# A change to a kernel

A Trainium2 kernel in raw Bass. Each change is traced through the code before it is run; then its result is given, and at the end why.

## The inputs

From the reference program:

~~~python
D_MODEL = 1024
BATCH = 1
SEQ = 256
DEPTH = 2
N_META = 16
DEEPNORM_ALPHA = (2 * DEPTH) ** 0.25
DEEPNORM_BETA = (8 * DEPTH) ** -0.25
LN_EPS = 1e-5
RG_WIDTH = 1344
RG_BLOCKS = 8
RG_BLOCK_W = RG_WIDTH // RG_BLOCKS
RG_CONV_W = 4
RG_C = 8.0
GLA_HEADS = 4
GLA_DK = D_MODEL // 2 // GLA_HEADS
GLA_DV = D_MODEL // GLA_HEADS
GLA_QK = GLA_HEADS * GLA_DK
GLA_VD = GLA_HEADS * GLA_DV
GLA_RANK = 16
GLA_TAU = 16.0
GLA_CHUNK = 64
GLA_PAD = (-N_META) % GLA_CHUNK
D_FF = 3584
N_EXPERTS = 8
TOP_K = 2
N_REC = (DEPTH + 1) // 2
N_GLA = DEPTH // 2
DEPTH_2 = 1
CHUNK = 64
Q_BLOCK = 128
EPS = 1e-6
MLA_HEADS = 8
MLA_NOPE = 64
MLA_ROPE = 32
MLA_QK = MLA_NOPE + MLA_ROPE
MLA_V = 64
MLA_Q_LORA = 384
MLA_KV_LORA = 256
ROPE_THETA = 10000.0
DIFF_HEADS = 4
DIFF_HEAD_DIM = 64
DIFF_V = 2 * DIFF_HEAD_DIM
REL_BUCKETS = 32
REL_MAX_DIST = 128
MIX_WIDTH = MLA_HEADS * MLA_V + DIFF_HEADS * DIFF_V
IN_WIDTH = sum(IN_WIDTHS)
IN_SPLITS = np.cumsum(IN_WIDTHS)[:-1].tolist()
N_GROUPS = 4
def setup_inputs(seed=0):
    out = dict(first_inputs(seed))
    for name, value in second_inputs(seed + 1).items():
        if name != "x":
            out[name + "_2"] = value
    return out
def setup_inputs(seed=0):
    import zlib
    import numpy as np
    out = dict(_drawn_inputs(seed))
    spreads = {}
    factors = {'rg_b_gates': 8.0,
     'gla_b_gate': 3.771,
     'gla_norm_g': 8.0,
     'b_ada_2': 2.726,
     'norm1_g_2': 6.603,
     'mla_cq_g_2': 8.0,
     'mla_ckv_g_2': 8.0,
     'mla_q_g_2': 8.0,
     'mla_k_g_2': 8.0,
     'diff_q_g_2': 8.0,
     'diff_k_g_2': 8.0,
     'lambda_q1_2': 8.0,
     'lambda_k1_2': 7.549,
     'lambda_q2_2': 8.0,
     'lambda_k2_2': 5.703,
     'diff_subln_g_2': 4.345,
     'norm2_g_2': 2.77,
     'b_rg_2': 7.099,
     'b_re_2': 8.0}
    for name, (base, spread) in spreads.items():
        noise = np.random.default_rng([zlib.crc32(name.encode()), seed]).standard_normal(out[name].shape)
        drawn = base * np.exp(spread * noise) if base else spread * noise
        out[name] = __import__('jax').numpy.asarray(drawn.astype(out[name].dtype))
    for name, factor in factors.items():
        out[name] = (out[name] * factor).astype(out[name].dtype)
    return out
~~~

## The kernel

This version passes the check below. Parts that the changes do not touch are left out, as marked.

~~~python
from contextlib import ExitStack
import math
import numpy as np
import concourse.bass as bass
from concourse import mybir
F32 = mybir.dt.float32
F32R = mybir.dt.float32r
I32 = mybir.dt.int32
U32 = mybir.dt.uint32
ALU = mybir.AluOpType
ACT = mybir.ActivationFunctionType
AX = mybir.AxisListType
# ... lines 13 to 15 left out
T = 272
# ... lines 17 to 29 left out
C_ID, C_CM, C_SM, C_AM, C_IF, C_UP, C_IO, C_END = 0, 128, 256, 528, 912, 928, 1056, 1312
# ... lines 31 to 48 left out
    def up(self, *keys, by=1):
        self.n += by
        for key in keys:
            self.value[key] = self.n
        return by
    def label(self, key):
        self.value[key] = self.n
    def at(self, *key):
        return 1 if Sig.counting else self.value[key]
# ... lines 58 to 63 left out
    def take(self, e, *key):
        while self.back[self.turn] is None:
            self.turn = (self.turn + 1) % 8
        i = self.turn
        self.turn = (i + 1) % 8
        for sig, *mark in self.back[i]:
            e.wait_ge(sig.s, sig.at(*mark))
        self.back[i] = None
        assert not Sig.counting or key not in self.of, key
        self.of[key] = i
        return self.ps[i]
    def give(self, key, *backs):
        self.back[self.of[key]] = backs
# ... lines 77 to 91 left out
    def add(self, key, rows, n, pieces, split=True, zero=False):
# ... lines 93 to 98 left out
        for sig in (*self.raw, *((self.hi, self.lo) if self.hi is not None else ())):
            sig.n = 0
def build(nc, d, out):
    ctx = ExitStack()
    sem = lambda name: ctx.enter_context(nc.semaphore(name))
    sb = lambda name, shape, dt=F32: ctx.enter_context(nc.sbuf_tensor(name, shape, dt))
    pe, act, dve, pool = (Sig(sem(f"s_{n}_done")) for n in ("pe", "act", "dve", "pool"))
    bank = Banks([ctx.enter_context(nc.psum_tensor(f"ps{i}", [128, 512], F32)) for i in range(8)])
# ... lines 107 to 111 left out
    with ExitStack() as own:
        right = lambda name, shape, dt=F32: own.enter_context(nc.sbuf_tensor(name, shape, dt, side="right"))
# ... lines 114 to 120 left out
    right = lambda name, shape, dt=F32: ctx.enter_context(nc.sbuf_tensor(name, shape, dt, side="right"))
    xg = right("xg", [128, 8, T])
# ... lines 123 to 125 left out
    lnt = sb("lnt", [128, 2048])
# ... lines 127 to 140 left out
    modc = sb("modc", [128, 48])
    row1 = sb("row1", [128, 512])
    flags = sb("flags", [128, 2], I32)
    idn = cst[:, C_ID:C_ID + 128]
# ... lines 145 to 197 left out
    def plan_first(S, key):
        w_in, w_out = d["moe_w_in"][0], d["moe_w_out"][0]
        def chunk(x, u, nm, gi, j):
            if nm == "d":
                part = lambda v: w_out[bass.ds(v, 1), 256 * j:256 * j + 256, :].rearrange("e (p k) n -> p (e k) n", p=128)
                m = 2
            else:
                o, n = GROUPS[gi]
                o, m = o + (3584 if nm == "u" else 0), 2048 // n
                part = lambda v: w_in[bass.ds(v, 1), 128 * m * j:128 * m * j + 128 * m, o:o + n].rearrange("e (k p) n -> p (e k) n", p=128)
# ... lines 208 to 236 left out
    R2 = Stream([Sig(sem(f"s_ring{i}_in")) for i in range(NRING)], None, None, pe, "second")
# ... lines 238 to 253 left out
    main.pe, main.act, main.dve, main.S, main.bank = pe, act, dve, R1, bank
    second = Main()
    second.pe, second.act, second.dve, second.S, second.bank = pe, act, dve, R2, bank
    ROUNDS1, ROUNDS2 = ("m1b", "m1c", "m1d"), ("m2b", "m2c", "m2d")
    again1, again2 = Again("m1", NRING1, plan_first, ROUNDS1), Again("m2", NRING, plan_pairs, ROUNDS2)
    at = [0]
# ... lines 260 to 264 left out
    def ph(name, shape, dt=F32):
        return phase_ctx[0].enter_context(nc.sbuf_tensor(f"{name}_{at[0]}", shape, dt))
# ... lines 267 to 300 left out
    bias = sb("bias", [128, 4, 384])
    pf = sb("pf", [128, 2])
    w1 = dict(hh=ph("hh", [128, 2, 1024], F32R), hl=ph("hl", [128, 2, 1024], F32R), ahm=ph("ahm", [128, 28, 128]),
# ... lines 304 to 306 left out
              yol=ph("yol", [128, 512], F32R), rk=ph("rk", [128, 2, 16]), one=ph("one", [128, 128]), cnt=ph("cnt", [128, 2]))
# ... lines 308 to 314 left out
    relt = lnt[:, 1024:2048]
# ... lines 316 to 319 left out
    rel, stp, pkb = relt[:, 0:384], relt[:, 384:768], relt[:, 768:1024].bitcast(I32)
    i2 = lnt[:, 0:512].bitcast(I32).rearrange("p (a n) -> p a n", a=2)
# ... lines 322 to 327 stand in the diff
    kk = ph("kk", [128, 2, 768])
    cq = ph("cq", [128, 2, 5, 256], F32R)
    qk0 = ph("qk0", [128, 2, 4, 256])
# ... lines 331 to 336 left out
    ones = ph("ones", [128, 128])
    gc = ph("gc", [128, 2, 8])
    gqk = ph("gqk", [128, 4])
    r4 = ph("r4", [128, 4])
    rq = ph("rq", [128, 2, 2, 8])
# ... lines 342 to 347 stand in the diff
              gs=ph("gs", [128, 3]), yh=ph("yh", [128, 1024], F32R), yl=ph("yl", [128, 1024], F32R), y=ph("y", [128, 2, 1024]),
              rk=ph("rk", [128, 2, 16]), one=ph("one", [128, 128]), cnt=ph("cnt", [128, 2]))
    more = ph("more", [128, 2, CW])
    br = ph("br", [128, 20])
    g2t = lnt[:, 0:1024]
# ... lines 353 to 369 left out
    def split_hi(e, S, s):
# ... lines 371 to 377 left out
        e.activation(whi[0:rows, s % NSPL, 0:n], raw[0:rows, i % NRAW, 0:n], ACT.Copy).then_inc(S.hi.s, S.hi.up((s,)))
# ... lines 379 to 408 left out
    def act_turn(e, key, tiles, nk, hi, gain=None, shift=None, tmp=None):
        c0, c1 = min(c for _, _, c in tiles), max(c + n for _, n, c in tiles)
        for k in range(nk):
            p, o = bank(key, k)[:, c0:c1], hi[:, k, c0:c1]
            if shift is not None:
                x = tmp[:, k % 2, 0:c1 - c0]
                if k % 2:
# ... lines 416 to 418 left out
                    e.activation(x, p, ACT.Identity, bias=shift(k), scale=gain(k)).then_inc(act.s, act.up())
# ... lines 420 to 422 left out
                e.activation(o, x, ACT.Copy).then_inc(act.s, act.up((key, "hi", k)))
                continue
            e.wait_ge(pe.s, pe.at(key, "T", k))
            if gain is not None and gain(k) is not None:
                e.activation(o, p, ACT.Copy, scale=gain(k)).then_inc(act.s, act.up((key, "hi", k)))
            else:
                e.activation(o, p, ACT.Copy).then_inc(act.s, act.up((key, "hi", k)))
    def dve_turn(e, key, tiles, nk, hi, lo, gain=None, shift=None, tmp=None):
# ... lines 431 to 460 left out
        for key in keys:
# ... lines 462 to 489 left out
    def act_modulation(e, j0, n):
        def columns(j):
            e.wait_ge(pe.s, pe.at("adac", j))
            for i in range(2):
                ins = e.activation(modc[:, 2 * j + i:2 * j + i + 1], bank("adac", j)[:, i:i + 1], ACT.Identity,
                                   bias=colA[:, 64 + 2 * j + i:65 + 2 * j + i])
                ins.then_inc(act.s, act.up(("ada_col", j)))
        for j in range(j0, j0 + n):
# ... lines 498 to 500 left out
            e.activation(ada_row[j % 2], bank("ada", j)[:, 0:256], ACT.Copy).then_inc(act.s, act.up(("ada_row", j)))
# ... lines 502 to 506 left out
    def dve_ln(e, key, tiles, ready, s, n_split, sums=True):
# ... lines 508 to 535 left out
    def act_ln(e, key):
        e.wait_ge(dve.s, dve.at(key, "stat"))
        e.activation(h[:, 0, :], h[:, 0, :], ACT.Identity, bias=rs[:, 0, 0:1], scale=rs[:, 1, 0:1]).then_inc(act.s, act.up((key, "norm")))
    def pool_ln(e, i, *after):
        sig = landed[f"ln{i}"]
        for s, *mark in after:
            e.wait_ge(s.s, s.at(*mark))
        e.dma_start(lng, d["ln_gain"][i // 2, i % 2:i % 2 + 1, :].partition_broadcast(128)).then_inc(sig.s, sig.up(by=16))
        e.dma_start(lnb, d["ln_bias"][i // 2, i % 2:i % 2 + 1, :].partition_broadcast(128)).then_inc(sig.s, sig.up(("all",), by=16))
# ... lines 545 to 568 left out
    def pool_setup(e):
        sig = landed["vec"]
        for o, n, s in ((0, 4, d["rg_conv_w"][0]), (4, 1, d["rg_conv_b"]), (5, 2, d["rg_b_gates"][0]), (7, 1, d["rg_lambda"])):
            e.dma_start(vec[o:o + n, :], s).then_inc(sig.s, sig.up(("all",), by=16))
        sig = landed["row"]
        for a, z, s in ((0, 32, d["ln_gain"].rearrange("i j (k p) -> (i j k) p", p=128)),
                        (32, 64, d["ln_bias"].rearrange("i j (k p) -> (i j k) p", p=128)),
                        (64, 112, flat8(d["b_ada_2"])), (112, 120, flat8(d["norm1_g_2"])), (120, 128, flat8(d["c_2"]))):
            e.dma_start(rowA[a:z, :], s).then_inc(sig.s, sig.up(by=16))
# ... lines 578 to 702 left out
    def act_rg(e):
# ... lines 704 to 725 left out
        for j in range(4):
# ... lines 727 to 731 left out
            for m in range(3 * j, 3 * j + 3):
                for g in range(2):
                    e.wait_ge(pe.s, pe.at("gt", m, g))
                    e.activation((R, I)[g][:, m, :], bank("gt", m, g)[0:112, 0:T], ACT.Sigmoid,
                                 bias=vT[:, m, 5 + g:6 + g]).then_inc(act.s, act.up(("gate", m, g)))
# ... lines 737 to 943 left out
    def pe_chan(e, key, j, first=None):
# ... lines 945 to 952 left out
    def pe_tokm(e, key, j, tiles, n, tx=None):
# ... lines 954 to 962 left out
    def pe_rows_out(e, key, acc, tiles, tx, between=(None,) * 4):
# ... lines 964 to 1064 left out
        e.activation(fl(E1), fl(E1), ACT.Ln, bias=1.0).then_inc(act.s, act.up(("ln1p",)))
        e.wait_ge(dve.s, dve.at("dec"))
        e.activation(fl(E1), fl(lg), ACT.Exp, scale=1.0 / 16).then_inc(act.s, act.up(("E1",)))
        e.activation(fl(E2), fl(lg), ACT.Exp, scale=-1.0 / 16).then_inc(act.s, act.up(("E2",)))
        e.activation(fl(E3), fl(bb), ACT.Exp, scale=1.0 / 16).then_inc(act.s, act.up(("E3",)))
        e.wait_ge(dve.s, dve.at("dec2"))
        e.activation(fl(E4), fl(lg), ACT.Exp, scale=1.0 / 16).then_inc(act.s, act.up(("E4",)))
# ... lines 1072 to 1078 left out
        for key, tiles, dst, f in (("gv", TILES, vt, ACT.Copy), ("gr", XTILES, rt, ACT.Silu)):
# ... lines 1080 to 1214 left out
        up = cst[:, C_UP:C_UP + 128]
# ... lines 1216 to 1229 left out
        for sig in (C.pe, C.act, C.dve):
# ... lines 1231 to 1252 left out
        for i, ((key, x, _, _, _, u), _, _, pieces, _, _) in enumerate(C.S.chunks):
# ... lines 1254 to 1278 left out
        key, rank, back, number, many = (srt[:, i, :] for i in range(5))
# ... lines 1280 to 1317 left out
    def pe_first(e, C, key, w, extra=None):
        bk = C.bank
# ... lines 1320 to 1338 left out
        def part(x, i):
# ... lines 1340 to 1382 left out
        def up(x, before):
            for i in range(4):
                e.wait_ge(C.act.s, C.act.at(key, "part", x, i))
            a = xg1[:, x % 2]
            step = 0
            for gi, (o, n) in enumerate(GROUPS):
                for nm in "gu":
                    ps_ = [bk.take(e, key, nm, x, gi, b) for b in range(n // 512)]
                    po = bk.take(e, key, nm + "o", x, gi)
                    for j in range(n // 256):
                        m = 2048 // n
                        both = pair_weights(e, C, SLOTS1, (key, x, nm, gi, j), m)
                        for k in range(m):
                            kk_ = m * j + k
                            for b in range(n // 512):
                                for v in range(2):
                                    e.matmul(ps_[b][64 * v:64 * v + 64, :], a[:, kk_, 64 * v:64 * v + 64],
                                             both[v][:, k, 512 * b:512 * b + 512], start=kk_ == 0, stop=kk_ == 7)
                        for k in range(m):
                            kk_ = m * j + k
                            for c in range(4):
                                ins = e.matmul(po[32 * c:32 * c + 32, 0:n // 4], a[:, kk_, 128:160], quarter(both[0][:, k, :], n, c),
                                               start=kk_ == 0, stop=kk_ == 7)
                        ins.then_inc(C.pe.s, C.pe.up(*pair_used(C, (key, x, nm, gi, j)), (key, nm, x, gi)))
                        step += 1
                        if step == 2 and before >= 0:
                            scatter(before)
                        if x + 1 < NP1 and step == 10:
                            choose_sel(x + 1)
                        if x + 1 < NP1 and 11 <= step < 15:
                            part(x + 1, step - 11)
                        if gi and nm == "g" and j == 0:
                            turn(x, gi - 1)
                        if extra is not None:
                            extra(e, x, step)
                    for b in range(n // 512):
                        bk.give((key, nm, x, gi, b), (C.act, key, "silu", x, gi, b) if nm == "g" else (C.dve, key, "mul", x, gi, b))
                    bk.give((key, nm + "o", x, gi), (C.act, key, "siluo", x, gi) if nm == "g" else (C.dve, key, "mulo", x, gi))
# ... lines 1421 to 1453 left out
    def act_first(e, C, key, w, extra=None):
        bk = C.bank
# ... lines 1456 to 1463 left out
        def part(x, i):
# ... lines 1465 to 1481 left out
        def up(x):
            step = 0
            for gi, (o, n) in enumerate(GROUPS):
                for nm in "gu":
                    for j in range(n // 256):
                        step += 1
                        if x + 1 < NP1 and step == 10:
                            choose_sel(x + 1)
                        if x + 1 < NP1 and 11 <= step < 15:
                            part(x + 1, step - 11)
                        if gi and nm == "g" and j == 0:
                            turn(x, gi - 1)
                        if extra is not None:
                            extra(e, x, step)
                    if nm == "g":
                        e.wait_ge(C.pe.s, C.pe.at(key, "g", x, gi))
                        for b in range(n // 512):
                            if gi or x:
                                y_, g_ = (x, gi - 1) if gi else (x - 1, 3)
                                e.wait_ge(C.pe.s, C.pe.at(key, "turno", y_, g_))
                            e.activation(w["sgm"][:, b, :], bk(key, "g", x, gi, b)[:, :], ACT.Silu).then_inc(
                                C.act.s, C.act.up((key, "silu", x, gi, b)))
                        e.activation(w["sgo"][:, 0:n // 4], bk(key, "go", x, gi)[:, 0:n // 4], ACT.Silu).then_inc(
                            C.act.s, C.act.up((key, "siluo", x, gi)))
        def down(x):
# ... lines 1507 to 1511 left out
            for q in range(2):
                e.activation(w["yh"][:, 512 * q:512 * q + 512], bk(key, "D", x, q)[:, :], ACT.Copy,
                             scale=w["gs"][:, x % 2, 0:1]).then_inc(C.act.s, C.act.up((key, "yh", x, q)))
# ... lines 1515 to 1522 left out
    def dve_first(e, C, key, w, r, extra=None):
        bk = C.bank
# ... lines 1525 to 1545 left out
        def up(x):
            step = 0
            for gi, (o, n) in enumerate(GROUPS):
                for nm in "gu":
                    for j in range(n // 256):
                        step += 1
                        if step == 2 and x:
                            gather_out(x - 1)
                        if extra is not None:
                            extra(e, x, step)
                e.wait_ge(C.pe.s, C.pe.at(key, "u", x, gi))
                for b in range(n // 512):
                    g = w["sgm"][:, b, :]
                    e.wait_ge(C.act.s, C.act.at(key, "silu", x, gi, b))
                    e.tensor_tensor(g, g, bk(key, "u", x, gi, b)[:, :], ALU.mult).then_inc(C.dve.s, C.dve.up((key, "mul", x, gi, b)))
                g = w["sgo"][:, 0:n // 4]
                e.wait_ge(C.act.s, C.act.at(key, "siluo", x, gi))
                e.tensor_tensor(g, g, bk(key, "uo", x, gi)[:, 0:n // 4], ALU.mult).then_inc(C.dve.s, C.dve.up((key, "mulo", x, gi)))
            choose(x + 2)
# ... lines 1565 to 1581 left out
        C = again1
# ... lines 1583 to 1600 left out
    def act_moe_parts(e, key, hh, src):
        for t in range(2):
            e.activation(hh(t), src(t), ACT.Copy).then_inc(act.s, act.up((key, "hh", t)))
# ... lines 1604 to 1652 left out
    def pe_route1(e):
        pe_router(e, "m1", 8, "rw1", "x4")
        e.wait_ge(dve.s, dve.at("m1", "one"))
# ... lines 1656 to 1665 left out
    def dve_route1(e):
# ... lines 1667 to 1669 left out
        e.memset(w1["one"][:, :], 1.0).then_inc(dve.s, dve.up(("m1", "one")))
# ... lines 1671 to 1678 left out
    def pool_route1(e):
# ... lines 1680 to 1682 left out
        for t in range(2):
            sig = landed[f"pos{t}"]
# ... lines 1685 to 1709 left out
        for i, (_, bk) in enumerate(STEPS):
# ... lines 1711 to 1713 left out
    def pool_rel(e):
        e.wait_ge(landed["relb"].s, landed["relb"].at("all"))
        e.wait_ge(dve.s, dve.at("dl"))
        for hh in range(4):
            e.wait_ge(pool.s, pool.n)
            e.tensor_scalar(bias[:, hh, :], cst[:, C_AM:C_AM + 384], rb[:, 60 + hh:61 + hh], None, ALU.add).then_inc(pool.s, pool.up())
            for i, (th, _) in enumerate(STEPS):
# ... lines 1721 to 1723 left out
                e.tensor_tensor(bias[:, hh, :], bias[:, hh, :], stp[:, :], ALU.add).then_inc(pool.s, pool.up())
# ... lines 1725 to 1728 left out
    def pe_pairs(e, C, key, w, extra=None):
        bk = C.bank
# ... lines 1731 to 1743 left out
        def part(x, q):
# ... lines 1745 to 1750 left out
            ins.then_inc(C.pe.s, C.pe.up((key, "part", x, q)))
# ... lines 1752 to 1767 left out
        def up(x, before):
            e.wait_ge(C.act.s, C.act.at(key, "part", x, 1))
            u = 128 * (x % 2)
            step = 0
            for nm in "gu":
                p = bk.take(e, key, nm, x)
                for kh in range(2):
                    both = pair_weights(e, C, SLOTS, (key, x, nm, kh), 4)
                    for k in range(4):
                        kk_ = 4 * kh + k
                        for v in range(2):
                            ins = e.matmul(p[64 * v:64 * v + 64, :], xg[:, kk_, u + 64 * v:u + 64 * v + 64], both[v][:, k, :],
                                           start=kk_ == 0, stop=kk_ == 7)
                    ins.then_inc(C.pe.s, C.pe.up(*pair_used(C, (key, x, nm, kh)), (key, nm, x)))
                    step += 1
                    if step == 1 and x + 1 < NP:
                        choose_sel(x + 1)
                    if step == 2 and before >= 0:
                        scatter(before)
                    if step in (2, 3) and x + 1 < NP:
                        part(x + 1, step - 2)
                    if extra is not None:
                        extra(e, x, step)
                bk.give((key, nm, x), (C.act, key, "silu", x) if nm == "g" else (C.dve, key, "mul", x))
# ... lines 1792 to 1809 left out
        part(0, 0)
        part(0, 1)
# ... lines 1812 to 1822 left out
    def act_pairs(e, C, key, w, extra=None):
        bk = C.bank
        def choose_sel(x):
# ... lines 1826 to 1830 left out
            e.activation(w["selT"][:, x % 3].rearrange("p t n -> p (t n)"), p[:, 0:256], ACT.Copy).then_inc(C.act.s, C.act.up())
            e.activation(w["gs"][:, x % 3:x % 3 + 1], p[:, 256:257], ACT.Copy).then_inc(C.act.s, C.act.up((key, "gs", x)))
# ... lines 1833 to 1840 stand in the diff
                e.wait_ge(C.pe.s, C.pe.at(key, "D", x - 2))
            e.activation(w["ah"][:, x % 2].rearrange("p k n -> p (k n)"), bk(key, "turn", x)[:, :], ACT.Copy).then_inc(
                C.act.s, C.act.up((key, "ah", x)))
        def up(x):
            for step in range(1, 5):
                if step == 1 and x + 1 < NP:
                    choose_sel(x + 1)
                if step == 2:
                    e.wait_ge(C.pe.s, C.pe.at(key, "g", x))
                    if x >= 2:
                        e.wait_ge(C.pe.s, C.pe.at(key, "turn", x - 2))
                    e.activation(w["sg"][:, x % 2, :], bk(key, "g", x)[:, :], ACT.Silu).then_inc(C.act.s, C.act.up((key, "silu", x)))
                if step in (2, 3) and x + 1 < NP:
                    part(x + 1, step - 2)
                if extra is not None:
                    extra(e, x, step)
        def down(x):
# ... lines 1858 to 1863 left out
            for q in range(2):
                e.activation(w["yh"][:, 512 * q:512 * q + 512], bk(key, "D", x, q)[:, :], ACT.Copy,
                             scale=w["gs"][:, x % 3:x % 3 + 1]).then_inc(C.act.s, C.act.up((key, "yh", x, q)))
# ... lines 1867 to 1875 left out
    def dve_pairs(e, C, key, w, r, extra=None):
        bk = C.bank
        def choose(x):
            if x >= NP:
                return
            if x >= 2:
                e.wait_ge(C.pe.s, C.pe.at(key, "part", x - 2, 1))
            for t in range(2):
                for u in range(2):
                    e.tensor_scalar(w["sel"][:, x % 2, t, 64 * u:64 * u + 64], cst[:, C_IO + CAP * r:C_IO + CAP * r + CAP],
                                    w["rk"][:, t, 2 * x + u:2 * x + u + 1], masks[:, t, 2 * x + u:2 * x + u + 1],
                                    ALU.is_equal, ALU.mult).then_inc(C.dve.s, C.dve.up((key, "sel", x)))
        def up(x):
            for step in range(1, 5):
                if step == 4:
                    g = w["sg"][:, x % 2, :]
                    e.wait_ge(C.act.s, C.act.at(key, "silu", x))
                    e.wait_ge(C.pe.s, C.pe.at(key, "u", x))
                    e.tensor_tensor(g, g, bk(key, "u", x)[:, :], ALU.mult).then_inc(C.dve.s, C.dve.up((key, "mul", x)))
                if extra is not None:
                    extra(e, x, step)
            choose(x + 2)
        def down(x):
            for q in range(2):
                o = slice(512 * q, 512 * q + 512)
                e.wait_ge(C.act.s, C.act.at(key, "yh", x, q))
                e.scalar_tensor_tensor(w["yl"][:, o], bk(key, "D", x, q)[:, :], w["gs"][:, x % 3:x % 3 + 1],
                                       w["yh"][:, o].bitcast(F32), ALU.mult, ALU.subtract).then_inc(C.dve.s, C.dve.up((key, "yl", x, q)))
        choose(0)
        choose(1)
        up(0)
        for x in range(NP):
            if x + 1 < NP:
                up(x + 1)
            down(x)
        e.wait_ge(C.pe.s, C.pe.at(key, "scat", NP - 1))
        for t in range(2):
            for q in range(2):
                o = w["y"][:, t, 512 * q:512 * q + 512]
                p = bk(key, "Y", t, q)[:, :]
                if r == 0:
                    ins = e.tensor_copy(o, p)
                else:
                    ins = e.tensor_tensor(o, o, p, ALU.add)
                ins.then_inc(C.dve.s, C.dve.up((key, "out")))
    def pairs_again(e, engine):
        C = again2
        wait_every(e, main, "round_m2")
        e.wait_ge(pool.s, pool.at("round_m2"))
        with e.If(e.value_load(flags[0:1, 1:2], min_val=0, max_val=1) != 0):
            if engine == "sp":
                load_ring(e, C, SLOTS, False)
            for r, key in enumerate(ROUNDS2):
# ... lines 1929 to 1931 left out
                elif engine == "act":
                    act_pairs(e, C, key, w2)
                    C.act.label(("end",))
                elif engine == "dve":
                    if r:
                        e.wait_ge(C.dve.s, C.dve.n)
                    dve_pairs(e, C, key, w2, r + 1)
# ... lines 1939 to 1941 left out
    src_n = lambda t, k: hn[:, t, 128 * k:128 * k + 128]
# ... lines 1943 to 1950 left out
    d_sq = [a[:, 0:1024].rearrange("p (t g n) -> p t g n", t=2, g=8) for a in (sq, hn.rearrange("p t n -> p (t n)"))]
    o2 = hn
    dq, dk, dv = pj[:, :, 672:1184], pj[:, :, 1184:1696], pj[:, :, 1696:2208]
    QK = [qk0, lnt[:, :].rearrange("p (a u n) -> p a u n", a=2, u=4)]
    SX = [a.rearrange("p (u n) -> p u n", u=4) for a in (Sx0[:, :], qq.rearrange("p t n -> p (t n)"))]
    PT = [a.rearrange("p (u m n) -> p u m n", u=4, m=3) for a in (sq[:, :], kk.rearrange("p t n -> p (t n)"))]
# ... lines 1957 to 1969 stand in the diff
        for o, n, s in ((0, 32, d["mla_q_g_2"][:, 64:96]), (32, 32, d["mla_k_g_2"][:, 64:96]), (64, 64, d["lambda_q1_2"]),
# ... lines 1971 to 1976 stand in the diff
                act.s, act.up((key, "sum")))
        e.wait_ge(dve.s, dve.at(key, "root"))
        e.activation(hn[:, 0, :], h[:, 0, :], ACT.Copy, scale=rs[:, 1, 0:1]).then_inc(act.s, act.up((key, "hn")))
    def dve_mean_sq(e, key):
        e.wait_ge(act.s, act.at(key, "sum"))
# ... lines 1982 to 1984 left out
        e.tensor_scalar(hn[:, 1, :], h[:, 1, :], rs[:, 1, 1:2], None, ALU.mult).then_inc(dve.s, dve.up((key, "hn")))
    def act_tokm(e, key, j, tiles, s, dst, f=ACT.Copy):
# ... lines 1987 to 1992 left out
    def pe_heads(e, B):
        w = 96 if B < 2 else 128
        qs, ks = (qq, kk) if B < 2 else (dq, dk)
        for u in range(4 if B < 2 else 2):
            hh = 4 * B + u if B < 2 else 2 * (B - 2) + u
            p = bank.take(e, "heads", B, u)
            for t in range(2):
                e.transpose(p[0:w, 128 * t:128 * t + 128], qs[:, t, w * hh:w * hh + w], idn)
                ins = e.transpose(p[0:w, 256 + 128 * t:384 + 128 * t], ks[:, t, w * hh:w * hh + w], idn)
            ins.then_inc(pe.s, pe.up(("heads", B, u)))
# ... lines 2003 to 2008 stand in the diff
            e.wait_ge(pe.s, pe.at("scores", B - 2, 3))
        for u in range(4 if B < 2 else 2):
            p = bank("heads", B, u)
            e.wait_ge(pe.s, pe.at("heads", B, u))
            e.activation(QK[i][0:n, 0, u, :], p[0:n, 0:256], ACT.Copy, scale=g).then_inc(act.s, act.up())
            e.activation(QK[i][0:n, 1, u, :], p[0:n, 256:512], ACT.Copy).then_inc(act.s, act.up(("heads", B, u)))
# ... lines 2015 to 2023 left out
    def dve_scores(e, B):
# ... lines 2025 to 2027 left out
        if B == 2:
            e.wait_ge(pool.s, pool.at("bias"))
        for u in range(4):
            hh = 4 * B + u if B < 2 else 4 * (B - 2) + u
            bm = cst[:, C_AM:C_AM + 384] if B < 2 else bias[:, hh // 2, :]
# ... lines 2033 to 2037 left out
        for t, (a, z) in enumerate(HALVES):
            e.tensor_reduce(S4[:, t, 0, :], x[:, :, a:z], AX.X, ALU.max, negate=True).then_inc(dve.s, dve.up(("max", B)))
# ... lines 2040 to 2054 left out
    def act_probs(e, B):
        if B >= 2:
            e.wait_ge(pe.s, pe.at("values", B - 2))
        e.wait_ge(dve.s, dve.at("norm"))
        for u in (0, 2):
            e.wait_ge(pe.s, pe.at("probs", B, u))
            e.activation(PT[B % 2][:, u].rearrange("p m q -> p (m q)"), bank("probs", B, u)[:, 0:384], ACT.Copy).then_inc(
                act.s, act.up(("probs", B, u)))
    def dve_probs(e, B):
        if B >= 2:
            e.wait_ge(pe.s, pe.at("values", B - 2))
# ... lines 2066 to 2069 left out
    def pe_values(e, B):
        bk = [bank.take(e, "values", B, t) for t in range(2)]
# ... lines 2072 to 2086 left out
        ins.then_inc(pe.s, pe.up(("values", B)))
        for t in range(2):
            bank.give(("values", B, t), (dve, "values", B, t))
    def dve_values(e, B):
# ... lines 2091 to 2098 left out
        e.wait_ge(pe.s, pe.at("values", B))
        for t in range(2):
            p = bank("values", B, t)[:, 0:4 * w].rearrange("p (u n) -> p u n", u=4)
            r = S4[:, t, 1, :].unsqueeze(2).to_broadcast([128, 4, w])
            o = o2[:, t, 256 * B:256 * B + 256]
            e.wait_ge(dve.s, dve.n)
            if B < 2:
                e.tensor_tensor(o.rearrange("p (u n) -> p u n", u=4), p, r, ALU.mult).then_inc(dve.s, dve.up(("values", B, t)))
            else:
                f = dq[:, t, :].rearrange("p (u n) -> p u n", u=4)
                e.tensor_tensor(f, p, r, ALU.mult).then_inc(dve.s, dve.up(("values", B, t)))
# ... lines 2110 to 2121 stand in the diff
        for q in range(2):
# ... lines 2123 to 2139 stand in the diff
        e.wait_ge(dve.s, dve.at("cq", "lo", 4))
        for j in range(2):
# ... lines 2142 to 2178 left out
        pe_turn(e, "x6", src_n, QTILES, 8)
        acc = {(t, q): bank.take(e, "wo", t, q) for t, _, _ in QTILES for q in range(2)}
        for j in range(4):
            wh, wl = (w.rearrange("p (i n) -> p i n", i=2) for w in weights(e, M, ("wo", j)))
            for i in range(2):
                k = 2 * j + i
                e.wait_ge(dve.s, dve.at("x6", "lo", k))
                for t, n, cc in QTILES:
                    for q in range(2):
# ... lines 2188 to 2204 stand in the diff
        split_hi(e, M, s + 1)
        act_turn(e, "x5", QTILES, 8, xh, gain_x2, shift_x2, tmpT)
# ... lines 2207 to 2211 left out
        for i, (o, n) in enumerate(((0, 384), (384, 256))):
            for t in range(2):
                e.wait_ge(act.s, act.n)
                e.activation(Sx0[:, 0:n], pj[:, t, o:o + n], ACT.Square, scale=n ** -0.5,
# ... lines 2216 to 2228 left out
        for j in range(2):
            for t in range(2):
                e.wait_ge(pe.s, pe.at("uq", j, t))
                e.activation(qq[:, t, 384 * j:384 * j + 384], bank("uq", j, t)[:, 0:384], ACT.Copy, scale=r4[:, t:t + 1]).then_inc(
# ... lines 2233 to 2235 left out
        for t in range(2):
            for q in range(2):
                pv = bank("ukv", t, q)[:, :].rearrange("p (h n) -> p h n", n=128)
                e.wait_ge(pe.s, pe.at("ukv", t, q))
                e.activation(k4[t][:, 4 * q:4 * q + 4, 0:64], pv[:, :, 0:64], ACT.Copy, scale=r4[:, 2 + t:3 + t]).then_inc(
# ... lines 2241 to 2269 left out
        e.activation(od2, od, ACT.Square).then_inc(act.s, act.up(("osq",)))
        act_turn(e, "x6", QTILES, 8, xh, gain_o)
# ... lines 2272 to 2282 stand in the diff
        f = [rot[:, 4 * m + i, :, :] for i in range(4)]
        if len(shape) == 4:
            f = [a.unsqueeze(2).to_broadcast(shape) for a in f]
# ... lines 2286 to 2293 left out
    def dve_head_rms(e, key, n, m, extra, dst):
# ... lines 2295 to 2298 left out
        e.tensor_reduce(r0, s, AX.X, ALU.add).then_inc(dve.s, dve.up())
        if extra is not None:
            e.wait_ge(dve.s, dve.n)
            e.tensor_tensor(r0, r0, extra.unsqueeze(2).to_broadcast([128, 2, 8]), ALU.add).then_inc(dve.s, dve.up())
# ... lines 2303 to 2305 left out
    def dve_angles(e):
# ... lines 2307 to 2330 left out
        for m in range(2):
            g1_, g2_ = (gbr2[:, 32 * m + 16 * i:32 * m + 16 * i + 16].unsqueeze(1).to_broadcast([128, 2, 16]) for i in range(2))
            for i, (x, f) in enumerate(((g1_, a3), (g2_, a2), (g2_, a3), (g1_, a2))):
                e.tensor_tensor(rot[:, 4 * m + i, :, :], x, f, ALU.mult).then_inc(dve.s, dve.up())
        for i in range(2):
# ... lines 2336 to 2339 left out
            e.tensor_reduce(l2[:, i:i + 1], lw[:, :], AX.X, ALU.add).then_inc(dve.s, dve.up(("lam",)))
        e.memset(gqk[:, 0:1], 1.0).then_inc(dve.s, dve.up())
        e.wait_ge(dve.s, dve.n)
# ... lines 2343 to 2355 stand in the diff
        dve_ln_finish(e, "ln3", 3, QTILES)
        split_lo(e, M, s)
        e.wait_ge(act.s, act.at("ada_col", 23))
        e.scalar_tensor_tensor(gc[:, 0, :], modc[:, 8:16], 1.0, colA[:, 112:120], ALU.add, ALU.mult).then_inc(dve.s, dve.up())
        e.scalar_tensor_tensor(gc[:, 1, :], modc[:, 32:40], 1.0, colB[:, 0:8], ALU.add, ALU.mult).then_inc(dve.s, dve.up())
        dve_mean_sq(e, "rms1")
        split_lo(e, M, s + 1)
# ... lines 2363 to 2368 stand in the diff
        e.wait_ge(act.s, act.at("lat"))
        e.tensor_scalar(rs[:, 0, 0:4], r4[:, :], RMS_EPS, None, ALU.add).then_inc(dve.s, dve.up())
# ... lines 2371 to 2376 stand in the diff
        for t in range(2):
# ... lines 2378 to 2395 left out
        e.tensor_tensor(k5[:, :, :, 0:64], k5[:, :, :, 0:64], rk16[:, :, :].unsqueeze(3).to_broadcast([128, 2, 8, 64]), ALU.mult).then_inc(
            dve.s, dve.up())
        for t in range(2):
            e.tensor_tensor(k4[t][:, :, 64:96], kpe[:, t, :].unsqueeze(1).to_broadcast([128, 8, 32]),
                            rk16[:, t, :].unsqueeze(2).to_broadcast([128, 8, 32]), ALU.mult).then_inc(dve.s, dve.up(("kk",)))
# ... lines 2401 to 2403 left out
        for i in range(2):
            r0 = rs[:, 0, 16 * i:16 * i + 16].rearrange("p (t g) -> p t g", t=2)
            e.wait_ge(act.s, act.at("dsq", i))
            e.tensor_reduce(r0, d_sq[i], AX.X, ALU.add).then_inc(dve.s, dve.up())
# ... lines 2408 to 2412 left out
        e.tensor_tensor(d5[1], d5[1], rd[:, 1].unsqueeze(3).to_broadcast([128, 2, 8, 64]), ALU.mult).then_inc(dve.s, dve.up())
# ... lines 2414 to 2430 left out
        e.tensor_reduce(r0, od2, AX.X, ALU.add).then_inc(dve.s, dve.up())
# ... lines 2432 to 2435 left out
        e.wait_ge(dve.s, dve.n)
# ... lines 2437 to 2449 stand in the diff
                e.tensor_tensor(pj[:, t, a], bank("wo", t, q)[:, :], g1t[:, a], ALU.mult).then_inc(dve.s, dve.up(("gated", t, q)))
                e.wait_ge(dve.s, dve.n)
# ... lines 2452 to 2469 stand in the diff
            e.wait_ge(s.s, s.at("end_mid"))
        sig = landed["br"]
        e.dma_start(br[:, 0:4], bcast("b_rg_2")).then_inc(sig.s, sig.up(by=16))
        e.dma_start(br[:, 4:20], bcast("b_re_2")).then_inc(sig.s, sig.up(("all",), by=16))
        pool.label(("round_m2",))
    def pe_route2(e):
        pe_router(e, "m2", 20, "rw2", "x7")
        e.wait_ge(dve.s, dve.at("m2", "one"))
        e.wait_ge(dve.s, dve.at("m2", "masks"))
        pe_moe_ranks(e, main, w2["one"], 16)
        e.wait_ge(dve.s, dve.at("m2", "gates"))
        e.wait_ge(dve.s, dve.at("m2", "hl"))
    def act_route2(e):
        e.wait_ge(pe.s, pe.at("end_mid"))
        e.wait_ge(dve.s, dve.at("end_mid"))
        act_moe_parts(e, "m2", hh2, hn_cols)
        e.wait_ge(dve.s, dve.at("group"))
        for t in range(2):
            e.activation(tw[:, t, 10:14], gw[:, t, 0:4], ACT.Exp, bias=tw[:, t, 9:10], accum_out=tw[:, t, 14:15]).then_inc(
                act.s, act.up(("group",)))
        act_top2(e, "m2")
    def dve_route2(e):
# ... lines 2492 to 2495 left out
        e.memset(w2["one"][:, :], 1.0).then_inc(dve.s, dve.up(("m2", "one")))
        dve_moe_parts(e, "m2", hh2, hl2, hn_cols)
        e.wait_ge(pe.s, pe.at("m2", "logits"))
        e.wait_ge(landed["br"].s, landed["br"].at("all"))
        e.tensor_tensor(gw[:, :, 0:20], logits("m2", 20), br[:, :].unsqueeze(1).to_broadcast([128, 2, 20]), ALU.add).then_inc(
# ... lines 2501 to 2522 left out
        dve_top2(e, "m2", 20, 16)
        e.wait_ge(dve.s, dve.n)
        e.tensor_tensor(tw[:, :, 4:5], tw[:, :, 4:5], tw[:, :, 15:16], ALU.mult).then_inc(dve.s, dve.up())
# ... lines 2526 to 2540 stand in the diff
            e.tensor_tensor(y2[:, t, :], y2[:, t, :], g2t[:, :], ALU.mult).then_inc(dve.s, dve.up())
            e.wait_ge(dve.s, dve.n)
            e.tensor_tensor(h[:, t, :], h[:, t, :], y2[:, t, :], ALU.add).then_inc(dve.s, dve.up(("result", t)))
    def sp_out(e):
        sig = landed["out"]
        for t in range(2):
            e.wait_ge(dve.s, dve.at("result", t))
            e.dma_start(out[0, 128 * t:128 * t + 128, :], h[:, t, :]).then_inc(sig.s, sig.up(("all",), by=16))
        e.wait_ge(sig.s, sig.at("all"))
    def sp_program(e):
# ... lines 2551 to 2555 left out
        load_ring(e, second, SLOTS, True)
        pairs_again(e, "sp")
        sp_out(e)
    def pe_program(e):
# ... lines 2560 to 2564 left out
        pe_first(e, main, "m1", w1)
        pe.label(("round_m1",))
# ... lines 2567 to 2573 stand in the diff
        M.stop = first_split
        act_setup(e)
# ... lines 2576 to 2580 left out
        act.label(("round_m1",))
        first_again(e, "act")
# ... lines 2583 to 2589 stand in the diff
        M.stop = first_split
        dve_setup(e)
# ... lines 2592 to 2596 left out
        dve.label(("round_m1",))
        first_again(e, "dve")
# ... lines 2599 to 2605 stand in the diff
    def pool_program(e):
        pool_setup(e)
# ... lines 2608 to 2621 left out
    for sig in (pe, act, dve, pool, *landed.values()):
        sig.n = 0
# ... lines 2624 to 2670 left out
~~~

## The check

Each version is built for the chip and then run in the instruction-level simulator with its race detector on. The run must end, and the outputs must be finite and agree with the reference within bounds. A version can fail by a data race, a semaphore race, a deadlock, NaN or inf, wrong values, a read of memory that it has not written, or a refusal by the build. The simulator fills memory that was never written with NaN and refuses most reads of bytes that still belong to an earlier tile.

## Change 1, to the kernel above

~~~diff
--- before.py
+++ after.py
@@ -322,6 +322,7 @@
     f2_ = lnt[:, 512:1024].rearrange("p (a n) -> p a n", a=2)
     phase()
     hn = sb("hn", [128, 2, 1024])
+    vg = sb("vg", [128, 8, 2])
     pj = ph("pj", [128, 2, 2208])
     sq = ph("sq", [128, 1536])
     qq = ph("qq", [128, 2, 768])
@@ -342,6 +343,9 @@
     rk16 = ph("rk16", [128, 2, 8])
     pe2 = ph("pe2", [128, 2])
     ssum = ph("ssum", [128, 4, 2, 2, 4])
+    vj = ph("vj", [128, 2, 8])
+    vm = ph("vm", [128, 8])
+    vp = ph("vp", [128, 8, 2, 8])
     phase()
     w2 = dict(hh=ph("hh", [128, 2, 8, 128], F32R), hl=ph("hl", [128, 2, 8, 128], F32R), ah=ph("ah", [128, 2, 4, 128]),
               sg=ph("sg", [128, 2, 512]), sel=ph("sel", [128, 2, 2, 128], F32R), selT=ph("selT", [128, 3, 2, 128], F32R),
@@ -1833,8 +1837,11 @@
         def part(x, q):
             u = 128 * (x % 2)
             e.wait_ge(C.pe.s, C.pe.at(key, "part", x, q))
-            e.activation(xg[:, 4 * q:4 * q + 4, u:u + 128], bk(key, "part", x, q)[:, :].rearrange("p (k n) -> p k n", k=4),
-                         ACT.Copy).then_inc(C.act.s, C.act.up((key, "part", x, q)))
+            e.wait_ge(dve.s, dve.at("vg"))
+            for k in range(4 * q, 4 * q + 4):
+                o = 128 * (k % 4)
+                e.activation(xg[:, k, u:u + 128], bk(key, "part", x, q)[:, o:o + 128], ACT.Identity, bias=vg[:, k, 1:2],
+                             scale=vg[:, k, 0:1]).then_inc(C.act.s, C.act.up((key, "part", x, q)))
         def turn(x):
             e.wait_ge(C.pe.s, C.pe.at(key, "turn", x))
             if x >= 2:
@@ -1957,13 +1964,12 @@
     dgs = [kk.rearrange("p t n -> p (t n)")[:, 512 * q:512 * q + 512].rearrange("p (a n) -> p a n", a=4) for q in range(2)]
     od = o2[:, :, 512:1024].rearrange("p t (h n) -> p t h n", n=128)
     od2 = dk.rearrange("p t (h n) -> p t h n", n=128)
-    g1t, gain2, shift2 = h[:, 2, :], lnt[:, 0:1024], lnt[:, 1024:2048]
+    g1t = h[:, 2, :]
     HALVES = ((0, 128), (128, 384))
     gain_x2, shift_x2 = (lambda k: gc[:, 0, k:k + 1]), (lambda k: modc[:, k:k + 1])
     gain_x3, shift_x3 = (lambda k: gc[:, 1, k:k + 1]), (lambda k: modc[:, 24 + k:25 + k])
     gain_cq = lambda k: colB[:, 8 + k:9 + k]
     gain_o = lambda k: gqk[:, 2:3] if k >= 4 else None
-    spreads = ((g1t, modc[:, 16:24]), (gain2, gc[:, 1, :]), (shift2, modc[:, 24:32]))
     def pool_mid(e):
         pool_ln(e, 3, (dve, "dl"), (pool, "bias"))
         sig = landed["small"]
@@ -1971,6 +1977,8 @@
                         (128, 64, d["lambda_k1_2"]), (192, 64, d["lambda_q2_2"]), (256, 64, d["lambda_k2_2"])):
             e.dma_start(gbr2[:, o:o + n], s.partition_broadcast(128)).then_inc(sig.s, sig.up(("all",), by=16))
         router_load(e, landed["rw2"], (d["w_rg_2"][0], 4), (d["w_re_2"][0], 16))
+        e.wait_ge(pe.s, pe.at("values", 3))
+        pool_diagonals(e, "g2", modc[:, 40:48])
     def act_mean_sq(e, key):
         for t in range(2):
             e.activation(hn[:, t, :], h[:, t, :], ACT.Square, scale=1.0 / 32, accum_out=rs[:, 0, t:t + 1]).then_inc(
@@ -2003,6 +2011,7 @@
             bank.give(("heads", B, u), (act, "heads", B, u))
     def act_heads(e, B):
         i, n = B % 2, 96 if B < 2 else 128
+        e.wait_ge(pe.s, pe.at("vj"))
         g = gqk[0:n, 0:1] if B < 2 else gqk[0:n, 1:2]
         e.wait_ge(dve.s, dve.at("misc"))
         if B >= 2:
@@ -2110,12 +2119,12 @@
                 f = dq[:, t, :].rearrange("p (h m n) -> p h m n", m=2, n=128)
                 e.wait_ge(dve.s, dve.n)
                 e.tensor_tensor(o.rearrange("p (h n) -> p h n", n=128), f[:, :, 0, :], f[:, :, 1, :], ALU.add).then_inc(dve.s, dve.up())
-    def pe_spread(e, key, one, dg):
+    def pe_spread(e, key, sig):
         for q in range(2):
             p = bank.take(e, "spread", key, q)
-            e.wait_ge(dve.s, dve.at("spread", key, q))
+            e.wait_ge(sig.s, sig.at("dg", key, q))
             for i in range(4):
-                ins = e.matmul(p[:, 128 * i:128 * i + 128], one[:, :], dg[q][:, i, :], start=True, stop=True)
+                ins = e.matmul(p[:, 128 * i:128 * i + 128], ones[:, :], dgs[q][:, i, :], start=True, stop=True)
             ins.then_inc(pe.s, pe.up(("spread", key, q)))
             bank.give(("spread", key, q), (act, "spread", key, q))
     def act_spread(e, key, dst):
@@ -2123,17 +2132,45 @@
             e.wait_ge(pe.s, pe.at("spread", key, q))
             e.activation(dst[:, 512 * q:512 * q + 512], bank("spread", key, q)[:, :], ACT.Copy).then_inc(
                 act.s, act.up(("spread", key, q)))
-    def dve_spread(e, key, cols, dg):
+    def act_diagonals(e, key, cols):
         for q in range(2):
             for i in range(4):
-                e.tensor_scalar(dg[q][:, i, :], idn, cols[:, 4 * q + i:4 * q + i + 1], None, ALU.mult).then_inc(
-                    dve.s, dve.up(("spread", key, q)))
+                e.activation(dgs[q][:, i, :], idn, ACT.Copy, scale=cols[:, 4 * q + i:4 * q + i + 1]).then_inc(
+                    act.s, act.up(("dg", key, q)))
+    def pool_diagonals(e, key, cols):
+        for q in range(2):
+            for i in range(4):
+                e.tensor_scalar(dgs[q][:, i, :], idn, cols[:, 4 * q + i:4 * q + i + 1], None, ALU.mult).then_inc(
+                    pool.s, pool.up(("dg", key, q)))
+    every = qk0[:, :, :, :].rearrange("p a u n -> p (a u n)")[:, 0:1024]
+    def dve_neighbours(e):
+        e.tensor_copy(vj[:, 0, :], gc[:, 1, :]).then_inc(dve.s, dve.up())
+        e.tensor_copy(vj[:, 1, :], modc[:, 24:32]).then_inc(dve.s, dve.up())
+        e.tensor_copy(every.rearrange("p (k m a) -> p k m a", k=8, m=8),
+                      idn.rearrange("p (a k) -> p k a", k=8).unsqueeze(2).to_broadcast([128, 8, 8, 16])).then_inc(dve.s, dve.up())
+        e.tensor_reduce(vm[:, :], idn.rearrange("p (k a) -> p k a", a=16), AX.X, ALU.add).then_inc(dve.s, dve.up(("vj",)))
+    def pe_neighbours(e):
+        p = bank.take(e, "vj")
+        e.wait_ge(dve.s, dve.at("vj"))
+        for k in range(8):
+            ins = e.matmul(p[:, 16 * k:16 * k + 16], every[:, 128 * k:128 * k + 128], vj[:, :, :].rearrange("p s k -> p (s k)"), start=True, stop=True)
+        ins.then_inc(pe.s, pe.up(("vj",)))
+        bank.give(("vj",), (dve, "vp"))
+    def dve_neighbours_end(e):
+        e.wait_ge(pe.s, pe.at("vj"))
+        e.tensor_tensor(vp[:, :, :, :], bank("vj")[:, 0:128].rearrange("p (k s n) -> p k s n", k=8, s=2),
+                        vm[:, :].unsqueeze(1).unsqueeze(1).to_broadcast([128, 8, 2, 8]), ALU.mult).then_inc(dve.s, dve.up(("vp",)))
+        e.wait_ge(dve.s, dve.n)
+        e.tensor_reduce(vg[:, :, :], vp[:, :, :, :], AX.X, ALU.add).then_inc(dve.s, dve.up(("vg",)))
     def pe_mid(e):
+        e.wait_ge(dve.s, dve.at("ones"))
+        pe_spread(e, "g1", act)
         e.wait_ge(act.s, act.at("rms1", "hn"))
         e.wait_ge(dve.s, dve.at("rms1", "hn"))
         pe_turn(e, "x5", src_n, QTILES, 8)
         for j in range(4):
             pe_tokm(e, "wi", j, QTILES, 256, "x5" if j == 0 else None)
+        pe_neighbours(e)
         e.wait_ge(act.s, act.at("wi", 2, 1))
         pe_turn(e, "cq", lambda t, k: pj[:, t, 128 * k:128 * k + 128], QTILES, 5)
         pe_tokm(e, "wi", 4, QTILES, 256)
@@ -2188,17 +2225,19 @@
                         ins = mm3(e, acc[t, q][:, :], xh[:, k, cc:cc + n], xl[:, k, cc:cc + n],
                                   wh[:, i, 512 * q:512 * q + 512], wl[:, i, 512 * q:512 * q + 512], k == 0, k == 7)
             ins.then_inc(pe.s, pe.up(("wo", j), used(M, ("wo", j))))
-            if j < 3:
-                pe_spread(e, j, ones, dgs)
         for t, q in acc:
             bank.give(("wo", t, q), (dve, "gated", t, q))
+        pe_spread(e, "g2", pool)
         e.wait_ge(act.s, act.at("rms2", "hn"))
         e.wait_ge(dve.s, dve.at("rms2", "hn"))
         pe_turn(e, "x7", src_n, QTILES, 8)
         pe.label(("end_mid",))
     def act_mid(e):
         s = first_split
+        act_diagonals(e, "g1", modc[:, 16:24])
         act_ln(e, "ln3")
+        e.wait_ge(pool.s, pool.at("bias"))
+        act_spread(e, "g1", g1t)
         split_hi(e, M, s)
         e.wait_ge(dve.s, dve.at("ln3", "full"))
         act_mean_sq(e, "rms1")
@@ -2272,11 +2311,10 @@
         for j in range(4):
             split_hi(e, M, s)
             s += 1
-            if j < 3:
-                act_spread(e, j, spreads[j][0])
         e.wait_ge(dve.s, dve.at("x1"))
         act_mean_sq(e, "rms2")
         act_turn(e, "x7", QTILES, 8, xh, gain_x3, shift_x3, tmpT)
+        act_spread(e, "g2", g2t)
         act.label(("end_mid",))
         return s
     def dve_rotate(e, x1, x2, o1, o2_, m, shape, s):
@@ -2343,13 +2381,13 @@
         e.tensor_tensor(gqk[0:64, 0:1], colB[0:64, 15:16], colB[0:64, 16:17], ALU.mult).then_inc(dve.s, dve.up())
         e.tensor_tensor(gqk[:, 1:2], colB[:, 13:14], colB[:, 14:15], ALU.mult).then_inc(dve.s, dve.up())
         e.tensor_scalar(gqk[:, 2:3], colB[:, 17:18], 1.0 - LAMBDA_INIT, None, ALU.mult).then_inc(dve.s, dve.up())
-        e.memset(ones[:, :], 1.0).then_inc(dve.s, dve.up())
         e.wait_ge(act.s, act.at("lam"))
         e.tensor_tensor(l2[:, 2:3], l2[:, 1:2], l2[:, 0:1], ALU.subtract).then_inc(dve.s, dve.up())
         e.wait_ge(dve.s, dve.n)
         e.tensor_scalar(l2[:, 2:3], l2[:, 2:3], -LAMBDA_INIT, None, ALU.add).then_inc(dve.s, dve.up(("misc",)))
     def dve_mid(e):
         s = first_split
+        e.memset(ones[:, :], 1.0).then_inc(dve.s, dve.up(("ones",)))
         dve_ln(e, "ln3", QTILES, None, s, 0, sums=False)
         e.wait_ge(act.s, act.at("ln3", "norm"))
         e.wait_ge(dve.s, dve.n)
@@ -2363,6 +2401,7 @@
         dve_turn(e, "x5", QTILES, 8, xh, xl, gain_x2, shift_x2, tmpT)
         split_lo(e, M, s + 2)
         s += NSPL
+        dve_neighbours(e)
         for j in range(4):
             split_lo(e, M, s)
             s += 1
@@ -2371,6 +2410,7 @@
         dve_rsqrt(e, r4[:, :], rs[:, 0, 0:4], rtmp[:, 0:4], ("r4",))
         dve_turn(e, "cq", QTILES, 5, cq[:, 0], cq[:, 1], gain_cq)
         dve_angles(e)
+        dve_neighbours_end(e)
         for j in range(3):
             split_lo(e, M, s)
             s += 1
@@ -2437,13 +2477,10 @@
         e.tensor_tensor(od, od, r1.unsqueeze(3).to_broadcast([128, 2, 4, 128]), ALU.mult).then_inc(dve.s, dve.up(("od",)))
         dve_turn(e, "x6", QTILES, 8, xh, xl, gain_o)
         for j in range(4):
-            if j < 3:
-                e.wait_ge(pe.s, pe.at("x6", "T", 7) if j == 0 else pe.at("spread", j - 1, 1))
-                dve_spread(e, j, spreads[j][1], dgs)
             split_lo(e, M, s)
             s += 1
         e.wait_ge(pe.s, pe.at("wo", 3))
-        e.wait_ge(act.s, act.at("spread", 0, 1))
+        e.wait_ge(act.s, act.at("spread", "g1", 1))
         for t in range(2):
             for q in range(2):
                 a = slice(512 * q, 512 * q + 512)
@@ -2452,18 +2489,11 @@
                 e.tensor_tensor(h[:, t, a], h[:, t, a], pj[:, t, a], ALU.add).then_inc(dve.s, dve.up(("x1",)))
         dve_mean_sq(e, "rms2")
         dve_turn(e, "x7", QTILES, 8, xh, xl, gain_x3, shift_x3, tmpT)
-        e.wait_ge(act.s, act.at("spread", 2, 1))
-        for t in range(2):
-            e.wait_ge(dve.s, dve.n)
-            e.tensor_tensor(hn[:, t, :], hn[:, t, :], gain2, ALU.mult).then_inc(dve.s, dve.up())
-            e.wait_ge(dve.s, dve.n)
-            e.tensor_tensor(hn[:, t, :], hn[:, t, :], shift2, ALU.add).then_inc(dve.s, dve.up())
         dve.label(("end_mid",))
         return s
     y2 = w2["y"]
     hh2, hl2 = (lambda t: w2["hh"][:, t]), (lambda t: w2["hl"][:, t])
     hn_cols = lambda t: hn[:, t, :].rearrange("p (j k) -> p k j", k=8)
-    dg2 = [y2[:, 0, 512 * q:512 * q + 512].rearrange("p (a n) -> p a n", a=4) for q in range(2)]
     groups = cst[:, C_IO:C_IO + 4].unsqueeze(2).to_broadcast([128, 4, 4])
     def pool_route2(e):
         for s in (pe, act, dve):
@@ -2526,15 +2556,6 @@
         dve_top2_gates(e, "m2", 16)
         dve_moe_ranks(e, w2, 16, flags[:, 1:2], CAP)
         e.wait_ge(dve.s, dve.n)
-    def pe_last_gate(e, x, step):
-        if (x, step) == (2, 4):
-            pe_spread(e, "g2", w2["one"], dg2)
-    def act_last_gate(e, x, step):
-        if (x, step) == (2, 4):
-            act_spread(e, "g2", g2t)
-    def dve_last_gate(e, x, step):
-        if (x, step) == (2, 4):
-            dve_spread(e, "g2", modc[:, 40:48], dg2)
     def dve_out(e):
         for t in range(2):
             e.wait_ge(dve.s, dve.n)
@@ -2567,7 +2588,7 @@
         first_again(e, "pe")
         pe_mid(e)
         pe_route2(e)
-        pe_pairs(e, second, "m2", w2, pe_last_gate)
+        pe_pairs(e, second, "m2", w2)
         pe.label(("round_m2",))
         pairs_again(e, "pe")
     def act_program(e):
@@ -2583,7 +2604,7 @@
         M.stop = len(M.split)
         act_mid(e)
         act_route2(e)
-        act_pairs(e, second, "m2", w2, act_last_gate)
+        act_pairs(e, second, "m2", w2)
         act.label(("round_m2",))
         pairs_again(e, "act")
     def dve_program(e):
@@ -2599,7 +2620,7 @@
         M.stop = len(M.split)
         dve_mid(e)
         dve_route2(e)
-        dve_pairs(e, second, "m2", w2, 0, dve_last_gate)
+        dve_pairs(e, second, "m2", w2, 0)
         dve.label(("round_m2",))
         pairs_again(e, "dve")
         dve_out(e)
~~~

### Trace

1. Hunks in order.
- New `vg` [128,8,2] (persistent); `vj`, `vm`, `vp` (phase tiles).
- `act_pairs.part`: one Copy becomes four Identity activations with `vg` scale and bias, after a wait on `dve.at("vg")`.
- `gain2`, `shift2`, `spreads` removed.
- `pool_mid`: waits for pe `("values", 3)`, then writes `dgs` (a view of `kk`).
- `act_heads`: waits for pe `("vj")`.
- `pe_spread` takes a signal and uses `ones`, `dgs`.
- New `act_diagonals`, `pool_diagonals`, `every` (a view of `qk0`), and three neighbour routines (bank "vj").
- `pe_mid`: spread g1 first, `pe_neighbours` after four "wi" chunks, spread g2 after "wo".
- `act_mid`: diagonals first; spread g1 into `h[:, 2, :]`; spread g2 into `lnt[:, 0:1024]`.
- `ones` memset moved to the top of `dve_mid`; the modulation of `hn` and the last-gate hooks removed.

2. Values of `vg`. `hn_cols` is `"p (j k) -> p k j", k=8`, so chunk k, row j holds feature 8j+k. Gains sit as col[p, n] = g[128n+p].
- `every[p, k, m, a] = idn[p, 8a+k]`, so lhsT column c = 16m+a is 1 where p = 8a+k.
- Matmul k gives out[c, (s, n)] = vj[8(c%16)+k, s, n] = g_s[128n + 8(c%16) + k].
- `vm[c, n]` is 1 for n = c//16, so `vg[c, k, s]` = g_s[128(c//16) + 8(c%16) + k] = g_s[8c+k].
- For c=0, k=0 this is feature 0; for c=17, k=3 it is 128+8+3 = 139 = 8·17+3; for c=127, k=7 it is 1023.
- s=0 is `gc[:, 1, :]` (scale), s=1 is `modc[:, 24:32]` (bias), as `part` uses them. The layout agrees, given that `part` on TensorE (lines left out) puts j on partitions.

3. Unfilled slots now hold the shift instead of zero. `yh` is scaled by `gs`, and `sel` is zero for those slots, so they add nothing. The router reads the "x7" turn, which applies `gain_x3`, `shift_x3` itself; removing the in-place update of `hn` leaves it unchanged.

4. Bank "vj". Eight matmuls with `start=True` write disjoint columns 16k:16k+16, none accumulating. The Trainium skill, PSUM — Partial Sum Buffer, states that a first matmul clears bits and not data, so all 128 columns survive. The reader waits on `pe.at("vj")`, raised on the last matmul; the bank returns on `(dve, "vp")`. `vp` has one PSUM input, `vm` being SBUF. `e.wait_ge(dve.s, dve.n)` separates the `vp` write from the reduce.

5. `dve_neighbours` on its own engine. It reads `gc[:, 1, :]`, written by VectorE before `dve_mean_sq(e, "rms1")`. That routine waits for act `(key, "sum")`, which follows only dve `("ln3", "full")`. But `dve_turn("x5")` follows act's turn, which follows pe's wait on dve `("rms1", "hn")`, a count later than the `gc` write. The read is covered through that chain. `modc[:, 24:32]` is covered by `act.at("ada_col", 23)`. The four writes go to distinct tiles and `("vj",)` is the count after all four.

6. `every` against `qk0`. `QK[0]` is rewritten by `act_heads`; the new `pe.at("vj")` wait puts that write after TensorE's reads of `every`.

7. `act_diagonals("g1")` is the first thing in `act_mid`, with no wait. It reads `modc[:, 16:24]`, written by ScalarE in `act_modulation`, and writes `dgs` = `kk` flat columns 0:1024. Is `modc` complete, and is the space under `kk` free? The modulation runs earlier on ScalarE; a same-engine wait between the two is not printed. `kk` is a phase tile allocated after `phase()`, so it may lie over `w1` tiles. The last users of those (scatter on TensorE, VectorE's output) were fenced in the old code by `act_ln`'s wait on dve `("ln3", "stat")`. The new writes come before that wait. `first_again(e, "act")` precedes them; its counterpart `pairs_again` opens with `wait_every(e, main, "round_m2")`, which waits on the round labels of TensorE, ScalarE and VectorE. The body of `first_again` and `phase()` are left out, so no conflict is shown. The same holds for the `ones` memset at the top of `dve_mid`.

8. Later writers of `kk`. ScalarE writes `k4` after pe `("ukv", t, q)`, a count later than `("spread", "g1", 1)`, so TensorE's reads of `dgs` are done.

9. `act_spread("g1")` writes `h[:, 2, :]` early. `dve_ln("ln3")` works on `QTILES`, two tiles, so the third tile is not read in the printed lines. The wait on pool `("bias")` points to a use in `pool_rel`, some of whose lines are left out; the wait closes it. The reader waits on `act.at("spread", "g1", 1)`.

10. `pool_diagonals("g2")` writes `kk` columns 0:1024, which is `PT[1]`, last read by `pe_values(3)`; the wait on `("values", 3)` closes that. ScalarE's and VectorE's writes of `PT[1]` precede those reads. `kk` as keys was last read by `pe_heads(1)`, an earlier count. `modc[:, 40:48]`: pe `("values", 3)` follows dve counts later than the wait on `("ada_col", 23)`. Operands are SBUF only and `pool_rel` shows the form; each core reads no bytes written by a neighbouring Pool instruction. The eight writes are disjoint.

11. `act_spread("g2")` writes `lnt[:, 0:1024]`, which is `QK[1]` (last read by scores B=3) and the LN rows (ln3). It waits on pe `("spread", "g2", q)`, later than all scores. `dve_out` reads `g2t`; `dve_route2` and `dve_pairs` wait on act counts past `end_mid` such as `("silu", x)`, so the read is ordered.

12. Cycles. Start: dve "ones" and act "dg" need nothing from pe; pe spreads; act waits on dve "stat" and pool "bias", both independent of pe's work in the mid phase (`pool_mid` itself waits on "bias"). A rotation that reaches the spread banks waits on act's spread, which precedes everything act needs from later pe work. "vj" bank: given back at `dve_neighbours_end`, after `dve_turn("cq")` and `dve_angles`. Pe takes after "vj": five "cq" banks and two for "wi" 4, seven in all, so the eighth take is the first to need "vp". That take belongs to a later chunk (lines left out); dve needs "lat", the cq turn and act "lam", among others, before "vp". Whether act's "lat" and "lam" precede work depending on that take is not printed; "lat" reads `pj` columns 0:672, available after "wi" 2.

13. End: four "wo" banks are given before spread g2 takes two. The eight "x7" takes follow, so the rotation can return to a spread bank. Does that close a cycle? After the two spread takes, x7 takes k=0..5 use the six other banks; k=6 lands on spread bank q=0 if each k takes its own bank. That take waits on act `("spread", "g2", 0)`. In `act_mid`, `act_spread(e, "g2", g2t)` stands after `act_turn(e, "x7", ..., 8, ...)`, which needs `bank(key, 6)` turned by pe. `act_turn` indexes `bank(key, k)` per k, and `take` advances `self.turn` by one per take, skipping only banks whose `back` is None. Spread banks have been given, so they are not skipped. The seventh x7 take waits on the spread copy, while act sits in `act_turn` at k=6 waiting for pe's turn of k=6 (`pe.at(key, "T", k)`; the shift branch's wait line is left out, but it must wait for that transposition).

14. Could several k share one bank? `pe_turn` is left out; two k mapping to one `of` entry cannot come from the printed `take`, which records one bank per key. With eight takes over eight banks every bank is visited, both spread banks included. The g1 case escaped because `act_spread("g1")` precedes `act_turn("x5")`.

15. Weighing. The cycle in step 13 holds on every schedule: pe waits for act's g2 copy, act waits for pe's x7 turn k=6. A fault at the `act_diagonals` of step 7, for which no fence is printed, would be met earlier but rests on unprinted lines. The forecast is a deadlock at the end of the mid phase.

Verdict before the run: it deadlocks (chance of passing: 14 in 100).

### Result

The version deadlocked.

~~~text
DeadlockException: Deadlock detected!
simulate(): machine quiescent with 14 timeline(s) still parked — deadlock:
  Core 0: ACT waits for DVE, DVE waits for PE, PE waits for ACT.
  The program has branches, so an instruction said to be still to come may never run.
  Core 0: ACT is stuck at I-39057 (Activation, kernel.py:427): s_dve_done (Sem102) is 966 and must be >= 967. DVE I-36249 (TensorScalarPtr, kernel.py:445) would add 1, but comes 1 instruction after I-36248, where DVE is stuck; 107 more instructions would add to it.
  Core 0: DVE is stuck at I-36248 (EventSemaphore, just before kernel.py:445): s_pe_done (Sem100) is 625 and must be >= 626. PE I-29600 (Matmult, kernel.py:410) would add 1, but comes 1 instruction after I-29599, where PE is stuck; 91 more instructions would add to it.
  Core 0: PE is stuck at I-29599 (Matmult, kernel.py:410): s_act_done (Sem101) is 612 and must be >= 616. ACT I-39057 (Activation, kernel.py:427) would add 1, but ACT is stuck at it; 121 more instructions would add to it.
  Cor
~~~

## Trying a fix

Step 13 found this: PE waits for `s_act_done` 616, likely `("spread", "g2", 0)`, while ACT stands at 612 inside the "x7" turn, behind DVE's 967 and PE's 626. The message is cut. A repair must copy both spread banks before `act_turn` x7.

~~~diff
--- before.py
+++ after.py
@@ -2314,6 +2314,6 @@
         e.wait_ge(dve.s, dve.at("x1"))
         act_mean_sq(e, "rms2")
+        act_spread(e, "g2", g2t)
         act_turn(e, "x7", QTILES, 8, xh, gain_x3, shift_x3, tmpT)
-        act_spread(e, "g2", g2t)
         act.label(("end_mid",))
         return s
~~~

`pe_spread` g2 needs only the pool diagonals and earlier bank returns, so ScalarE's copies no longer depend on an x7 transpose, and both banks come back in time. The old code kept gain and shift in `lnt` across this turn, so `tmpT` likely lies elsewhere. The main risk is a second fault after the mid phase, or a race around the `g1` diagonals and reused phase space, that the deadlock hid. Chance of passing: 77 in 100.

The patched version passed the check.

The run confirms that the mid phase and the path taken after it complete in the simulator; the patched version was not run on a chip. The patch cures the cycle and gives up no part of the change. "must copy both spread banks before `act_turn` x7" is too strong: `pe_spread` after the turn would also break it. "needs only the pool diagonals and earlier bank returns" omits TensorE's "wo" products, queued ahead. `tmpT`'s place was a guess at left-out lines.

## Why change 1 failed

The code decides it: `take` waits for the marks left by `give` and goes round eight banks, so a bank's release must not stand, in its engine's program, behind work that needs a later take of that bank.

In the original kernel the mid-phase `act_spread` calls stood inside the "wo" loop, ahead of the turn, and this protected the rotation.

A chip would hang too (not run): the waits cannot be met on any schedule, a cause that the Trainium skill, Debugging Trainium Hangs, lists.

The trace in hindsight. Step 13 decided it. One link is incomplete: step 13 has act "waiting for pe's turn of k=6", repeated in step 15, but ACT waits for that transposition only through DVE, as the message shows. Steps 13 and 14 assumed one bank per k in the left-out `pe_turn`; the gap from 612 to 616 supports that. In step 5, "The four writes go to distinct tiles" is false: two of them fill disjoint halves of `vj`, so they still do not overlap. Steps 5, 7, 9 and 12 rested on left-out lines. No second fault was named, and none showed. The `act_diagonals` of step 7, for which no fence is printed, and the "vj" rotation of step 12 stand unchanged in the patched version, where the simulator raised nothing; the chip was not run.

To carry over. When a change adds or moves the take of a PSUM bank from a rotating allocator, or the copy that releases it, count the takes until the rotation returns to that bank. The release must be issued before that engine waits, directly or through another engine, on the work behind that take.
